# A change to a kernel

A Trainium2 kernel in Tile. Each change is traced through the code before it is run; then its result is given, and at the end why.

## The inputs

From the reference program:

~~~python
D_MODEL = 2048
BATCH = 1
SEQ = 256
DEPTH = 1
MLA_HEADS = 8
MLA_NOPE = 128
MLA_ROPE = 64
MLA_QK = MLA_NOPE + MLA_ROPE
MLA_V = 128
Q_LORA = 512
KV_LORA = 256
ROPE_THETA = 10000.0
Q_BLOCK = 128
ML_HEADS = 8
ML_DQK = 128
ML_DV = 128
ML_CONV = 4
ML_CHUNK = 64
F_BIAS_LO = 3.0
F_BIAS_HI = 6.0
MLA_W = MLA_HEADS * MLA_V
ML_W = ML_HEADS * ML_DV
N_GROUPS = 4
EXP_PER_GROUP = 8
N_EXPERTS = N_GROUPS * EXP_PER_GROUP
TOP_K = 2
D_FF_EXPERT = 512
EPS = 1e-6
IN_SIZES = (Q_LORA, KV_LORA, MLA_ROPE, 2 * ML_HEADS * ML_DQK, ML_HEADS * ML_DV, ML_W, ML_HEADS, ML_HEADS, D_MODEL, D_MODEL)
IN_COLS = Q_LORA + KV_LORA + MLA_ROPE + 2 * ML_HEADS * ML_DQK + ML_HEADS * ML_DV + ML_W + 2 * ML_HEADS + 2 * D_MODEL
kernel_name = "hybrid_mla_mlstm_hmoe_adaln"
~~~

The reference program's inputs, by name, type and shape:

~~~text
x: float32 [1, 256, 2048]
c: float32 [1, 2048]
positions: int32 [1, 256]
w_ada: float32 [1, 2048, 12288]
b_ada: float32 [1, 12288]
norm_mix_g: float32 [1, 2048]
w_in: float32 [1, 2048, 9040]
q_a_norm_g: float32 [1, 512]
w_uq: float32 [1, 512, 1536]
kv_a_norm_g: float32 [1, 256]
w_ukv: float32 [1, 256, 2048]
q_norm_g: float32 [1, 192]
k_norm_g: float32 [1, 192]
conv_w: float32 [1, 4, 2048]
conv_b: float32 [1, 2048]
b_mlstm_gates: float32 [1, 2, 8]
mlstm_norm_g: float32 [1, 1024]
w_proj_a: float32 [1, 1024, 2048]
w_proj_b: float32 [1, 1024, 2048]
w_out: float32 [1, 2048, 2048]
norm_ffn_g: float32 [1, 2048]
w_group: float32 [1, 2048, 4]
b_group: float32 [1, 4]
w_router: float32 [1, 2048, 32]
b_router: float32 [1, 32]
w_gate_e: float32 [1, 32, 2048, 512]
w_up_e: float32 [1, 32, 2048, 512]
w_down_e: float32 [1, 32, 512, 2048]
~~~

## The kernel

This version passes the check below. Parts that the changes do not touch are left out, as marked.

~~~python
from contextlib import ExitStack
import numpy as np
import concourse.bass as bass
import concourse.tile as tile
from concourse import mybir
from concourse._compat import with_exitstack
F32 = mybir.dt.float32
F32R = mybir.dt.float32r
I32 = mybir.dt.int32
U32 = mybir.dt.uint32
AF = mybir.ActivationFunctionType
ALU = mybir.AluOpType
AX = mybir.AxisListType
PSUM = bass.MemoryType.PSUM
P = 128
T = 256
D = 2048
KT = D // P
H = 8
EPS = 1e-6
# ... lines 21 to 41 stand in the diff
ADA_SKIP = 12
HEAD_N = 7 + HEAD_QK
WHOLE = 8
def _slots(*spec):
    out, n = {}, 0
    for name, w in spec:
        out[name] = slice(n, n + w)
        n += w
    return out, n
COLS, NCOLS = _slots(("b_ada", 96), ("mix_g", 16), ("qa_g", 4), ("kva_g", 2), ("qn_g", 1), ("qr_g", 1), ("kn_g", 1),
                     ("kr_g", 1), ("conv_w", 64), ("conv_b", 16), ("ml_g", 8), ("ffn_g", 16), ("gate_b", 16),
                     ("route_b", 36), ("inv", 1), ("cond", 16))
CONST, NCONST = _slots(("ident", 128), ("ustrict", 128), ("iota1", 128), ("giota", 32), ("eiota", 32),
                       ("ltmask", 32), ("static", 32), ("ecol", 1), ("scol", 1))
MASKS, NMASKS = _slots(("causal", 128), ("mask_st", 384), ("upper", 256), ("rot", 128), ("dup", 128), ("sel8", 64), ("sel2", 8))
DENSE = 0
HEAVY = [("dense", 0)]
LIGHT = [("stack", r, 4) for r in (3, 7, 11)] + [("stack", 1, 2)] + [("stack", r, 4) for r in (15, 19, 23)]
LAST = ("stack", 27, 4)
@with_exitstack
# ... lines 62 to 68 stand in the diff
    big = ctx.enter_context(tc.tile_pool(name="big", bufs=9))
    w4 = ctx.enter_context(tc.tile_pool(name="w4", bufs=W4))
    gx = ctx.enter_context(tc.tile_pool(name="gx", bufs=8))
    def bank(name):
# ... lines 73 to 78 stand in the diff
        return x.rearrange("p a t -> p (a t)")
    def by2(x):
        return x.rearrange("p (a t) -> p a t", t=T)
    xs = keep.tile([P, KT, T], F32, name="xs")
    cols = keep.tile([P, NCOLS], F32, name="cols")
    const = keep.tile([P, NCONST], F32, name="const")
    mod = keep.tile([P, 96], F32, name="mod")
    gs = keep.tile([P, 2, KT], F32, name="gs")
# ... lines 87 to 96 left out
    def con(name, a=0, b=None, p1=P):
        s = CONST[name]
        return const[:p1, s.start + a:(s.stop if b is None else s.start + b)]
    ident = con("ident")
    crow = u8("crow")
    nc.sync.dma_start(crow[0:1], c)
    for i in range(2):
        nc.sync.dma_start(xs[:, 8 * i:8 * i + 8], xT[:, 8 * i:8 * i + 8])
# ... lines 105 to 107 left out
    cond = u8("cond")
    for i in range(4):
        s = slice(i * 512, (i + 1) * 512)
        b = bank("cb")
        pe.matmul(b, ones[0:1], crow[0:1, s], start=True, stop=True)
        act.activation(cond[:, s], b, AF.Silu)
    pool.memset(lg, NEG)
    vec.tensor_scalar(bada1, col("b_ada", 0, 96), 1.0, None, op0=ALU.add)
    def ada(i):
        raw = u8("raw")
        nc.sync.dma_start(raw, w_ada[i])
        vec.scalar_tensor_tensor(raw, raw, 1.0, cond, op0=ALU.mult, op1=ALU.mult, accum_out=mod[:, i:i + 1])
    def ada_bias(a, b):
        vec.tensor_tensor(mod[:, a:b], mod[:, a:b], col("b_ada", a, b - a), op=ALU.add)
    def ada_gain(which, k0, k1, base, g):
        s = slice(base + k0, base + k1)
        if k1 - k0 == 1:
            vec.tensor_scalar(gs[:, which, k0:k1], mod[:, s], bada1[:, s], col(g, k0), op0=ALU.add, op1=ALU.mult)
        else:
            vec.tensor_tensor(gs[:, which, k0:k1], mod[:, s], bada1[:, s], op=ALU.add)
            vec.tensor_tensor(gs[:, which, k0:k1], gs[:, which, k0:k1], col(g, k0, k1 - k0), op=ALU.mult)
# ... lines 129 to 134 stand in the diff
    masks = a1.tile([P, NMASKS], F32, name="masks")
    def msk(name, a=0, b=None, p1=P):
        s = MASKS[name]
        return masks[:p1, s.start + a:(s.stop if b is None else s.start + b)]
# ... lines 139 to 145 stand in the diff
        return by2(t2(name, dt))
    def split(raw):
        n = raw.shape[-1]
        both = w8("whl", F32R)
        hi, lo = both[:, :n], both[:, 1024:1024 + n]
        keep = tc.keep_in_program_order if pinned else lambda x: x
        keep(act.activation(hi, raw, AF.Copy))
        keep(vec.tensor_tensor(lo, raw, hi.bitcast(F32), op=ALU.subtract))
        return hi, lo
    pinned = []
    def split_act(src, name, make=None):
        hi, lo = [make(name + x, "tx" + x, F32R) if make else pair(name + x, F32R) for x in "hl"]
        act.activation(hi, src, AF.Copy)
        vec.tensor_tensor(lo, src, hi.bitcast(F32), op=ALU.subtract)
        return hi, lo
    def mm3(out, wh, wl, xh, xl, first, last):
        pe.matmul(out, wh, xh, start=first, stop=False)
        pe.matmul(out, wh, xl, start=False, stop=False)
        pe.matmul(out, wl, xh, start=False, stop=last)
    ssum = bank("ssum")
    for i in range(8):
        sq = pair("sq")
        act.activation(sq, xs[:, 2 * i:2 * i + 2], AF.Square)
        for j in range(2):
            pe.matmul(ssum[:, :T], ones, sq[:, j], start=i + j == 0, stop=i + j == 8)
    rstd = t2("rstd")
    rsqrt(rstd[:, :T], ssum[:, :T], D)
    hh = [u8("hh", F32R).rearrange("p (k t) -> p k t", t=T) for _ in range(2)]
    hl = [u8("hl", F32R).rearrange("p (k t) -> p k t", t=T) for _ in range(2)]
# ... lines 175 to 179 left out
    ada_done = {47: lambda: ada_bias(32, 48), 79: lambda: ada_gain(1, 0, KT, 64, "ffn_g"),
                63: lambda: ada_bias(48, 64), 95: lambda: ada_bias(80, 96)}
    side, pend = [], []
    ticks, headless = [0], [False, 0]
    def step():
        while side:
            try:
                next(side[0])
                return
            except StopIteration:
                side.pop(0)
    def tick():
# ... lines 192 to 195 left out
        if headless[1] > ADA_SKIP and rest_ada and (ticks[0] * ADA_NUM) // ADA_DEN > ((ticks[0] - 1) * ADA_NUM) // ADA_DEN:
            i = rest_ada.pop(0)
            ada(i)
            ada_done.get(i, lambda: None)()
    def emit():
        w, fn, after = pend.pop(0)
# ... lines 202 to 205 left out
    def push(raw, fn, after=None):
        pend.append((split(raw), fn, after))
        if len(pend) > 1:
            emit()
    def flush():
        while pend:
            emit()
    def load(src):
        raw = u8("raw")
        nc.sync.dma_start(raw, src)
        return raw
    def push_block(raw, out, kt, xh, xl, after=None):
        for h in range(kt // 8):
            def fn(wh, wl, h=h):
                for k in range(8):
                    n = h * 8 + k
                    s = slice(k * P, (k + 1) * P)
                    mm3(out, wh[:, s], wl[:, s], xh(n), xl(n), n == 0, n == kt - 1)
            push(raw[:, h * 1024:(h + 1) * 1024], fn, after if h == kt // 8 - 1 else None)
    def evac(src, name, gain=None):
        t = t2(name)
        if gain:
            act.activation(t, src, AF.Identity, scale=col(gain))
        else:
            act.activation(t, src, AF.Copy)
        return by2(t)
    def square(src):
        t = t2("sq")
        act.activation(t, src, AF.Square)
        return by2(t)
    hb = [bank("hb") for _ in range((HEAD_N + 1) // 2)]
    hblk = [hb[i // 2][:, (i % 2) * T:(i % 2 + 1) * T] for i in range(HEAD_N)]
    part = {}
    def half_pair(src, half, after):
        raw = load(src[half])
        b = bank("hp")
        for i in range(2):
            push_block(raw[:, i * 1024:(i + 1) * 1024], b[:, i * T:(i + 1) * T], 8, lambda k: hhk(k + 8 * half),
                       lambda k: hlk(k + 8 * half), (lambda: after(b)) if i else None)
    def v_half(nh, half, after):
        vb = [bank("vb") for _ in range(2)]
        for g in range(2):
            raw = load(w_mlv[nh, 2 * half + g])
            for q in range(2):
                def fn(wh, wl, n0=g * 4 + q * 2):
                    for j in range(2):
                        n = n0 + j
                        k = n + 8 * half
                        ns = slice(j * 512, j * 512 + 512)
                        for tt in range(2):
                            ts = slice(tt * P, (tt + 1) * P)
                            pe.matmul(vb[tt], hhk(k)[:, ts], wh[:, ns], start=n == 0, stop=False)
                            pe.matmul(vb[tt], hlk(k)[:, ts], wh[:, ns], start=False, stop=False)
                            pe.matmul(vb[tt], hhk(k)[:, ts], wl[:, ns], start=False, stop=n == 7)
                push(raw[:, q * 1024:(q + 1) * 1024], fn, (lambda: after(vb)) if g == 1 and q == 1 else None)
            yield
# ... lines 262 to 268 stand in the diff
        def after(bs):
            for key, b in zip(keys, bs if isinstance(bs, list) else [bs]):
                vec.tensor_tensor(part[key], b, part[key], op=ALU.add)
            if then:
                then()
        return after
    def first_halves():
        for i in range(6):
            half_pair(w_half[i], 0, keep_part(("qk", i)))
            yield
        for nh in range(2):
            yield from v_half(nh, 0, keep_part(("v", nh, 0), ("v", nh, 1)))
# ... lines 281 to 283 left out
    trig = t2("trig")
    cs, sn = trig[:, :T], trig[:, T:]
    def rope_tables():
        pi = a2.tile([P, T], I32, name="pi", tag="t2")
        nc.sync.dma_start(pi, pos.to_broadcast([P, T]))
        pf = t2("pf")
# ... lines 290 to 292 left out
        kq, uq = t2("kq"), t2("uq")
# ... lines 294 to 302 left out
    cq, sqc, ckv, nar, qk = [], [], [], [], [None] * 8
    def conv(i, src):
        if qk[i // 2] is None:
            qk[i // 2] = pairx("qk", "txh")
        t = qk[i // 2]
        y = t[:, i % 2]
        act.activation(y, src, AF.Identity, bias=col("conv_b", i), scale=col("conv_w", 48 + i))
        for s in (1, 2, 3):
            vec.scalar_tensor_tensor(y[:, s:], src[:, :T - s], col("conv_w", 16 * (3 - s) + i), y[:, s:],
# ... lines 312 to 314 left out
    def head_out():
        cq.extend(evac(hb[i], "cq") for i in range(2))
        ckv.append(evac(hb[2], "ckv"))
        nar.append(t2("nar"))
        act.activation(nar[0][:, :T], hblk[6], AF.Copy)
        sqc.extend(square(hb[i]) for i in range(3))
        yield
        tc.keep_in_program_order(act.activation(trig, trig, AF.Sin))
# ... lines 323 to 345 left out
        for i, (src, g, rr) in enumerate(((cq[0], "qa_g", r[:, :T]), (cq[1], "qa_g", r[:, :T]), (ckv[0], "kva_g", r[:, T:]))):
# ... lines 347 to 352 left out
    vv, kro = [], []
# ... lines 354 to 381 left out
        if which not in stat:
# ... lines 383 to 396 left out
    def q_gemm():
        for ch in (2, 0, 1):
            raw = load(w_uq[ch])
            for half in range(2):
                b = bank("qb")
                def fn(wh, wl, b=b):
                    for j in range(2):
                        for k in range(4):
                            s = slice(j * 512 + k * P, j * 512 + (k + 1) * P)
                            xh, xl = cn[k // 2]
# ... lines 407 to 417 left out
    def k_rope():
        kb = bank("kb")
        pe.matmul(kb[:, :T], msk("dup", p1=64), nar[0][0:64, :T], start=True, stop=True)
        kd = t2("kd")
        vec.tensor_scalar(kd[:, :T], kb[:, :T], col("kr_g"), None, op0=ALU.mult)
        act.activation(kd[:, T:], kb[:, :T], AF.Square)
        kro.append(None)
        kro.append(kd[:, T:])
# ... lines 426 to 429 left out
    def qk_scale():
        rqf = rq.rearrange("p a h -> p (a h)")
        act.activation(rqf, stat["q"][:, 0:16], AF.Sqrt, bias=epsc, scale=1.0 / 192)
        row = a2.tile([8, T], F32, name="rrow", tag="t2")
        act.activation(row, stat["k"][:8, :T], AF.Sqrt, bias=epsc[:8], scale=1.0 / 192)
        vec.reciprocal(rqf, rqf)
        vec.tensor_scalar(rqf, rqf, SC, None, op0=ALU.mult)
        vec.reciprocal(row, row)
        yield
        act.activation(sel2, msk("sel2", p1=40), AF.Copy)
# ... lines 440 to 452 left out
    def kv_gemm():
        xh, xl = cn[2]
        raw = load(w_ukv[0])
        for half in range(2):
            bs = [bank("kb") for _ in range(2)]
            def fn(wh, wl, bs=bs):
                for i in range(4):
                    for k in range(2):
                        s = slice(i * 256 + k * P, i * 256 + (k + 1) * P)
                        mm3(bs[i // 2][:, (i % 2) * T:(i % 2 + 1) * T], wh[:, s], wl[:, s], xh[:, k], xl[:, k], k == 0, k == 1)
            def after(bs=bs, half=half):
                for i in range(2):
                    s = square(bs[i])
                    kn[2 * half + i] = evac(bs[i], "kn", "kn_g")
                    side.append(head_stat("k", 2 * half + i, s, kro[1]))
            push(raw[:, half * 1024:(half + 1) * 1024], fn, after)
        raw = load(w_ukv[1])
        for nh in range(2):
            vb = [bank("vb") for _ in range(2)]
            def fn(wh, wl, vb=vb):
                for k in range(2):
                    ns = slice(k * 512, k * 512 + 512)
                    for tt in range(2):
                        ts = slice(tt * P, (tt + 1) * P)
                        pe.matmul(vb[tt], xh[:, k, ts], wh[:, ns], start=k == 0, stop=False)
                        pe.matmul(vb[tt], xl[:, k, ts], wh[:, ns], start=False, stop=False)
                        pe.matmul(vb[tt], xh[:, k, ts], wl[:, ns], start=False, stop=k == 1)
# ... lines 480 to 486 stand in the diff
            push(raw[:, nh * 1024:(nh + 1) * 1024], fn, after)
    def vslice(v, st, h):
        return v[h // 4][st][:, (h % 4) * P:(h % 4 + 1) * P]
    oT = [None] * 4
    def score(out, h, ts, ns):
        pr = h // 2
        pe.matmul(out, qn[pr][:, h % 2, ts], kn[pr][:, h % 2, ns], start=True, stop=False)
        pe.matmul(out, qr[pr // 2][:, pr % 2, ts], kr[pr][:, h % 2, ns], start=False, stop=True)
    def softmax(s, h0, nh, w, tt):
        sv = s.rearrange("p (h w) -> p h w", w=w)
        mx = a1.tile([P, 8], F32, name="mx", bufs=4)
        vec.tensor_reduce(mx[:, :nh], sv, axis=AX.X, op=ALU.max)
        vec.scalar_tensor_tensor(mx[:, :nh], mx[:, :nh], -1.0, rq[:, tt, h0:h0 + nh], op0=ALU.mult, op1=ALU.mult)
        for h in range(nh):
            act.activation(sv[:, h], sv[:, h], AF.Exp, bias=mx[:, h:h + 1], scale=rq[:, tt, h0 + h:h0 + h + 1],
                           accum_out=mx[:, 4 + h:5 + h])
        vec.reciprocal(mx[:, 4:4 + nh], mx[:, 4:4 + nh])
        vec.tensor_tensor(sv, sv, mx[:, 4:4 + nh, None].to_broadcast([P, nh, w]), op=ALU.mult)
        return sv
    def attend():
        for quad in range(2):
            sb = bank("sb")
            for i in range(4):
                score(sb[:, i * P:(i + 1) * P], quad * 4 + i, slice(0, P), slice(0, P))
            s = t2("sm")
            vec.tensor_tensor(s.rearrange("p (h w) -> p h w", w=P), sb.rearrange("p (h w) -> p h w", w=P),
                              msk("causal")[:, None, :].to_broadcast([P, 4, P]), op=ALU.add)
# ... lines 514 to 516 left out
            for pr in range(2):
                hp = quad * 2 + pr
                sb = bank("sb")
                for i in range(2):
                    score(sb[:, i * T:(i + 1) * T], hp * 2 + i, slice(P, T), slice(0, T))
                s = t2("sm")
                sv, bv = by2(s), by2(sb)
                act.activation(sv[:, :, 0:P], bv[:, :, 0:P], AF.Copy)
                vec.tensor_tensor(sv[:, :, P:T], bv[:, :, P:T], msk("causal")[:, None, :].to_broadcast([P, 2, P]), op=ALU.add)
                p1.append(softmax(s, hp * 2, 2, T, 1))
                yield
            yield
            for pr in range(2):
                hp = quad * 2 + pr
                pts = []
                for i in range(2):
# ... lines 533 to 536 left out
                    pt = t2("pt")
                    act.activation(pt[:, :384], pb[:, :384], AF.Copy)
                    pts.append(pt)
                yield
                ob = bank("ob")
                for i in range(2):
                    h = hp * 2 + i
                    pt = pts[i]
                    pe.matmul(ob[:, i * T:(i + 1) * T], vslice(vv, 0, h), pt[:, :T], start=True, stop=False)
# ... lines 546 to 550 left out
        for nh in range(2):
# ... lines 552 to 556 left out
    def ml_gates():
        li = a1.tile([P, 2, 8], F32, name="li")
        lf = a1.tile([P, 6, 16], F32, name="lf")
        gb = bank("gb")
# ... lines 561 to 563 left out
        gv = gb.rearrange("p (a c) -> p a c", c=P)
# ... lines 565 to 572 left out
        vec.tensor_scalar(u, e, 1.0, None, op0=ALU.add)
# ... lines 574 to 576 left out
        vec.tensor_tensor(d, d, u, op=ALU.mult)
        vec.tensor_tensor(l, l, d, op=ALU.subtract)
        vec.tensor_scalar(f, f, 0.0, None, op0=ALU.min)
        vec.tensor_tensor(nlf, l, f, op=ALU.subtract)
# ... lines 581 to 598 left out
        sc = [a2.tile([8, 384], F32, name=f"sc{i}", tag="t2") for i in range(2)]
# ... lines 600 to 619 left out
    def ml_heads():
        acol, m = ml["acol"], ml["m"]
        db = bank("db")
        for h in range(H):
# ... lines 624 to 630 left out
            dd = t2("dd")
# ... lines 632 to 647 left out
        dn = a2.tile([8, T], F32, name="dn", tag="t2")
# ... lines 649 to 651 left out
        dn = split_rows(dn)
# ... lines 653 to 677 left out
    def wide_gemm(srcs, name, xh, xl, after):
        bs = [bank(name) for _ in range(2)]
        last = 4 * len(srcs) - 1
        for g, src in enumerate(srcs):
            raw = load(src)
            for q in range(2):
# ... lines 684 to 691 left out
                push(raw[:, q * 1024:(q + 1) * 1024], fn, (lambda: after(bs)) if 4 * g + 2 * q + 1 == last else None)
    firsts, n_first = first_halves(), 0
    for k in range(KT):
        ada(16 + k)
        ada(k)
        raw = u8("raw")[:, :HEAD_N * P]
        nc.sync.dma_start(raw, w_head[k])
# ... lines 699 to 702 left out
        if k == KT - 1:
# ... lines 704 to 706 left out
        hp = t2("hp")
        vec.scalar_tensor_tensor(hp[:, :T], xs[:, k], gs[:, 0, k:k + 1], rstd[:, :T], op0=ALU.mult, op1=ALU.mult)
        if k < WHOLE:
            h = hp[:, T:]
            act.activation(h, hp[:, :T], AF.Identity, bias=mod[:, k:k + 1])
            for j in range(HEAD_N):
                pe.matmul(hblk[j], raw[:, j * P:(j + 1) * P], h, start=k == 0 and j % 2 == 0, stop=False)
            act.activation(hhk(k), h, AF.Copy)
            vec.tensor_tensor(hlk(k), h, hhk(k).bitcast(F32), op=ALU.subtract)
# ... lines 716 to 718 left out
        act.activation(hhk(k), hp[:, :T], AF.Identity, bias=mod[:, k:k + 1])
        vec.scalar_tensor_tensor(hlk(k), hp[:, :T], mod[:, k:k + 1], hhk(k).bitcast(F32), op0=ALU.add, op1=ALU.subtract)
        for j0, j1 in ((0, 6), (6, HEAD_N)):
            def fn(wh, wl, j0=j0, j1=j1, k=k):
                for j in range(j0, j1):
                    s = slice((j - j0) * P, (j - j0 + 1) * P)
                    mm3(hblk[j], wh[:, s], wl[:, s], hhk(k), hlk(k), k == 0 and j % 2 == 0,
                        k == KT - 1 and (j % 2 == 1 or j == HEAD_N - 1))
            push(raw[:, j0 * P:j1 * P], fn, after_head if k == KT - 1 and j1 == HEAD_N else None)
        while n_first < 14 * (k - 7) // 8:
            next(firsts)
            n_first += 1
    for _ in firsts:
        pass
    for i in range(6):
        half_pair(w_half[i], 1, add_part(("qk", i), then=lambda i=i: side.append(conv_pair(i))))
# ... lines 735 to 738 left out
    side += [qk_scale(), ml_gates(), attend()]
    def gate_out(pr):
        def then():
            so[pr] = part["o", pr]
            act.activation(so[pr], so[pr], AF.Sigmoid)
        return add_part(("o", pr), then=then)
    for pr in range(4):
        half_pair(w_half[6 + pr], 1, gate_out(pr))
    flush()
    side.append(ml_heads())
    mixed, gated, mxs = [None] * 4, [None] * 4, [None] * 8
# ... lines 750 to 756 stand in the diff
    def turn_over(nh):
        for j in range(2):
            b = bank("mt")
            for i in range(2):
                for tt in range(2):
                    o = i * T + tt * P
                    pe.transpose(b[:, o:o + P], gated[nh][tt][:, (2 * j + i) * P:(2 * j + i + 1) * P], ident)
            mxs[2 * nh + j] = split_act(by2(b), "mx")
    def proj(i):
        nh = i % 4
        src, w = (oT, w_pa) if i < 4 else (hm, w_pb)
        def after(bs):
            store = mixed if i < 4 else gated
            for tt in range(2):
                t = store[nh][tt]
                vec.tensor_tensor(t, bs[tt], t, op=ALU.mult)
                if i >= 4:
                    vec.tensor_tensor(t, t, mixed[nh][tt], op=ALU.add)
            if i >= 4:
                turn_over(nh)
        if nh == 0:
            while src[3] is None:
                step()
        wide_gemm([w[nh, g] for g in range(2)], "pjb", pick(src, 0), pick(src, 1), after)
    for i in range(8 + GATE_AHEAD):
        if i < 8:
            gate(i)
        if i >= GATE_AHEAD:
            proj(i - GATE_AHEAD)
    def slab(e, w, ch):
        return w[bass.ds(e, 1), ch].rearrange("a p k -> p (a k)")
    def expert_slab(r, w, ch):
# ... lines 789 to 820 stand in the diff
            else:
                cw = bank("cw")
                pe.matmul(cw[:, :T], sel_w(), weights(), start=True, stop=True)
                wt = s2("wt")
                act.activation(wt[:, :T], cw[:, :T], AF.Copy)
            for f in range(4):
                g, dst = gb[f][:, :T], at[f // 2][:, (f % 2) * T:(f % 2 + 1) * T]
                bc = bias[:, 4 * u + f:4 * u + f + 1]
                y = wt[:, T:] if u else dst
                act.activation(bc, gb[f][:, T:T + 1], AF.Copy)
                vec.tensor_tensor(y, g, rstd2, op=ALU.mult)
                if u == 0:
                    act.activation(dst, y, AF.Silu, bias=bc)
# ... lines 834 to 866 stand in the diff
    nc.scalar.dma_start(wr, w_rt)
    accs = t2("accs")
# ... lines 869 to 887 stand in the diff
    for n in range(KT):
        b = bank("wo")
        def after(b=b, n=n):
            vec.scalar_tensor_tensor(xs[:, n], b[:, :T], mod[:, 32 + n:33 + n], xs[:, n], op0=ALU.mult, op1=ALU.add)
            sq = t2("sq") if n else accs
# ... lines 893 to 917 stand in the diff
    rsqrt(rstd2, sb2[:, :T], D)
# ... lines 919 to 925 stand in the diff
    vec.tensor_scalar(lsb, lsb, lcol, None, op0=ALU.add)
    tb = bank("tb")
    for tt in range(2):
        for i, x in ((0, lsb), (2, rstd2[:36])):
# ... lines 930 to 966 stand in the diff
            for tt in range(2):
                for i in range(4):
                    pe.transpose(rb[tt][:, i * P:(i + 1) * P], xs[:, 4 * q + i, tt * P:(tt + 1) * P], ident)
            s = slice(q * 512, (q + 1) * 512)
            keep = tc.keep_in_program_order if pinned else lambda x: x
            keep(act.activation(xr[0][:, s], rb[0], AF.Copy))
            keep(vec.tensor_copy(xr[1][:, s], rb[1]))
            yield
    R = {}
    def router():
        tv = tb[:, 0:T].rearrange("p (a c) -> p a c", c=P)
        rb = col("route_b", 0, 36)
        vec.tensor_tensor(lg[:, :, 0:4], tv[:, :, 0:4], rb[:, None, 0:4].to_broadcast([P, 2, 4]), op=ALU.add)
        vec.tensor_tensor(lg[:, :, 8:40], tv[:, :, 4:36], rb[:, None, 4:36].to_broadcast([P, 2, 32]), op=ALU.add)
        rcol = small("rcol", [P, 2])
        act.activation(rcol, tb[:, T:].rearrange("p (a c) -> p a c", c=P)[:, :, 0], AF.Copy)
        R["rcol"] = rcol
        work = s2("work")
        parts, n = [], 0
        for shape in ((2, 2, 32), (2, 32), (2, 32), (2, 32), (2, 2, 8), (2, 2, 8), (2, 8), (2, 8)):
            w = int(np.prod(shape))
            pat = "p (a b c) -> p a b c" if len(shape) == 3 else "p (a b) -> p a b"
            parts.append(work[:, n:n + w].rearrange(pat, **dict(zip("abc", shape))))
# ... lines 990 to 1015 left out
        rank = small("rank", [32, 1])
        perm = small("perm", [32, 32])
# ... lines 1018 to 1020 left out
        vec.scalar_tensor_tensor(rk[:, 32:64], cnt[:, 0:32], cnt[:, 32:33], rk[:, 0:32], op0=ALU.is_gt, op1=ALU.add,
                                 accum_out=rank)
        vec.tensor_scalar(perm, con("eiota", p1=32), rank, None, op0=ALU.is_equal)
# ... lines 1024 to 1055 left out
        qT = small("qT", [32, 2, T])
# ... lines 1057 to 1069 left out
        R.update(qs=qs, qT=qT, perm=perm)
# ... lines 1071 to 1074 left out
        vec.tensor_scalar(cap, rank, 3.0, 32.0, op0=ALU.is_lt, op1=ALU.mult)
# ... lines 1076 to 1089 left out
        R.update(spill=spill, permo=permo)
        yield
    reg = {}
    def expert(r):
        if r not in reg:
            reg[r] = nc.sync.value_load(R["order"][0:1, r:r + 1], min_val=0, max_val=NE - 1)
        return reg[r]
    routed = {}
    def used(r):
        if r not in routed:
            routed[r] = nc.sync.value_load(R["order"][0:1, 32 + r:33 + r], min_val=0, max_val=2 * T) != 0
        return routed[r]
    def store(i):
        nc.sync.dma_start(outT[:, 4 * i:4 * i + 4], xs[:, 4 * i:4 * i + 4])
    def accumulate(d, src):
        vec.scalar_tensor_tensor(xs[:, d], src, mod[:, 80 + d:81 + d], xs[:, d], op0=ALU.mult, op1=ALU.add)
    def prep(r0, E):
        C = P // E
        qs = R["qs"]
        G = s2("G")
        gt = [G[:, tt * P:(tt + 1) * P] for tt in range(2)]
        gw = [G[:, T + tt * P:T + (tt + 1) * P] for tt in range(2)]
        for tt in range(2):
            g3 = gt[tt].rearrange("p (e s) -> p e s", e=E)
            vec.tensor_tensor(g3, qs[:, 0, tt, r0:r0 + E, None].to_broadcast([P, E, C]),
                              con("iota1", 0, C)[:, None, :].to_broadcast([P, E, C]), op=ALU.is_equal)
            vec.tensor_tensor(gw[tt].rearrange("p (e s) -> p e s", e=E), g3,
                              qs[:, 1, tt, r0:r0 + E, None].to_broadcast([P, E, C]), op=ALU.mult)
            vec.tensor_scalar(gt[tt], gt[tt], R["rcol"][:, tt:tt + 1], None, op0=ALU.mult)
        cb = bank("cb")
        for tt in range(2):
            pe.transpose(cb[:, tt * P:(tt + 1) * P], gw[tt], ident)
        gT = s2("gT", F32R)
        wc = mo.tile([P, 1], F32, name="wc", bufs=3)
        vec.tensor_reduce(wc, cb[:, :T], axis=AX.X, op=ALU.add)
        vec.tensor_scalar(gT[:, :T], cb[:, :T], 0.0, None, op0=ALU.is_gt)
        xg = u8("xg")
        for q in range(4):
            b = bank("xb")
            for i in range(4):
                k = 4 * q + i
                for tt in range(2):
                    pe.matmul(b[:, i * P:(i + 1) * P], xr[tt][:, k * P:(k + 1) * P], gt[tt], start=tt == 0, stop=tt == 1)
            dst = xg[:, q * 512:(q + 1) * 512]
            for i in range(4):
                k, ks = 4 * q + i, slice(i * P, (i + 1) * P)
                if i % 2:
                    vec.tensor_scalar(dst[:, ks], b[:, ks], gs[:, 1, k:k + 1], mod[:, 48 + k:49 + k], op0=ALU.mult, op1=ALU.add)
                else:
                    act.activation(dst[:, ks], b[:, ks], AF.Identity, bias=mod[:, 48 + k:49 + k], scale=gs[:, 1, k:k + 1])
        return xg, gT, wc
    pre = {}
    def together(calls):
        head = calls[-1]()
        with tc.issue_after(head.ins):
            for call in calls[:-1]:
                call()
    def stack(r0, E, last):
        C = P // E
        xg, gT, wc = pre[r0]
        ranks = range(r0, r0 + E)
        gu = [bank("gu") for _ in range(2)]
        def packed(out, x, k, ws, cut, first, stop):
            def one(j):
                return lambda: pe.matmul(out[j * C:(j + 1) * C, :], x[:, k * P + j * C:k * P + (j + 1) * C], ws[j][:, cut],
                                         start=first, stop=stop)
            return [one(j) for j in range(E)]
        for m in range(8):
            ch = 4 * (m % 2) + m // 2
            u, k0 = ch // 4, 4 * (ch % 4)
            ws = [fetch_used(expert_slab(n, w_gu, ch), n) for n in ranks]
            calls = []
            for i in range(4):
                k = k0 + i
                calls.append(packed(gu[u], xg, k, ws, slice(i * 512, (i + 1) * 512), k == 0, k == KT - 1))
# ... lines 1165 to 1169 left out
        s = s2("s")
        act.activation(s, gu[0], AF.Silu)
        vec.scalar_tensor_tensor(s, gu[1], wc, s, op0=ALU.mult, op1=ALU.mult)
# ... lines 1173 to 1176 left out
        aT = s2("aT")
        act.activation(aT, ab, AF.Copy)
        def finish(ch, yb, parts=1):
            yh, yl = s2("yh", F32R), s2("yl", F32R)
            for i in range(parts):
                s = slice(i * 512 // parts, (i + 1) * 512 // parts)
                act.activation(yh[:, s], yb[:, s], AF.Copy)
                vec.tensor_tensor(yl[:, s], yb[:, s], yh[:, s].bitcast(F32), op=ALU.subtract)
            return ch, yh, yl
        def combine(ch, yh, yl):
            for pr in range(2):
                ob = bank("ob")
                for i in range(2):
                    ds_ = slice((2 * pr + i) * P, (2 * pr + i + 1) * P)
                    o = ob[:, i * T:(i + 1) * T]
                    pe.matmul(o, yh[:, ds_], gT[:, :T], start=True, stop=False)
                    pe.matmul(o, yl[:, ds_], gT[:, :T], start=False, stop=True)
                for i in range(2):
                    accumulate(4 * ch + 2 * pr + i, ob[:, i * T:(i + 1) * T])
# ... lines 1196 to 1202 stand in the diff
            together(calls[0])
            for group in calls[1:3]:
                for call in group:
                    call()
            if final:
                for n, slot in zip(ranks, ws):
                    nc.sync.dma_start(slot[:, 3 * 512:], expert_slab(n, w_dn, ch)[:, 3 * 512:], cond=used(n))
                combine(*done)
                done = None
# ... lines 1212 to 1215 left out
            if done:
                combine(*done)
            done = finish(ch, yb, 2 if final else 1)
            if final:
                assert streams[0] is None
                for i in range(3):
                    store(i)
            yield E
        combine(*done)
        if last:
            store(3)
    route, tiles = router(), x1_rows()
    for what in FIRST:
# ... lines 1229 to 1235 stand in the diff
        pass
    pinned.clear()
# ... lines 1238 to 1244 stand in the diff
        for i in range(-1 if gen else 0, len(units)):
            if i >= 0:
                if not ready(units[i]):
                    pre[units[i][1]] = prep(*units[i][1:])
                gen = unit(units[i])
            for what in gen:
                if what != "act":
                    yield what
                else:
                    if i + 1 < len(units) and not ready(units[i + 1]):
                        pre[units[i + 1][1]] = prep(*units[i + 1][1:])
                    yield "act"
# ... lines 1257 to 1264 stand in the diff
            i = 1 - i
        got = next(streams[i], None)
        if got == "act":
# ... lines 1268 to 1279 stand in the diff
            for _ in stream([LAST]):
                pass
            for k in range(4):
                store(k)
        n_spill = nc.values_load(R["spill"][0:1, 32:33], min_val=0, max_val=NE - 1)
        with tc.For_i(0, n_spill, 1) as i:
# ... lines 1286 to 1299 stand in the diff
_TWO_PI = 2.0 * np.pi
C1 = 6.28125
C2 = float(np.float32(np.floor((_TWO_PI - C1) * 2.0 ** 21) / 2.0 ** 21))
C3 = float(np.float32(_TWO_PI - C1 - C2))
def _constants():
    k = np.zeros((P, NCONST), np.float32)
    m = np.zeros((P, NMASKS), np.float32)
# ... lines 1307 to 1332 left out
    st = np.where(e == DENSE, -1.0e6, 0.0)
# ... lines 1334 to 1337 left out
def _layout(v):
# ... lines 1339 to 1347 left out
    part = [w_in[:, o[i]:o[i + 1]] for i in range(10)]
    cq, ckv, kpe, mqk, mlv, mlo, mi, mf, ga, gb = part
    gap = np.zeros((D, 24), w_in.dtype)
    head = np.concatenate([cq, ckv, kpe, mi, gap, mf, gap, mqk[:, :P * HEAD_QK]], 1).reshape(KT, P, HEAD_N * P)
# ... lines 1352 to 1356 left out
    blk = np.concatenate([wide(ga), wide(gb)], 0)
# ... lines 1358 to 1365 left out
    gu = np.concatenate([f("w_gate_e")[0], f("w_up_e")[0]], 2)
    gu = gu.reshape(NE, 4, 4, P, 2, 512).transpose(0, 4, 1, 3, 2, 5).reshape(NE, 8, P, 2048)
    dn = f("w_down_e")[0].reshape(NE, 4, P, 4, 512).transpose(0, 3, 2, 1, 4).reshape(NE, 4, P, 2048)
# ... lines 1369 to 1409 left out
def kernel(**inputs):
# ... lines 1411 to 1413 left out
    arrays, args = {}, []
    for name, a in _layout(inputs).items():
        a = np.ascontiguousarray(a)
        arrays[f"in_{name}_dram"] = a
        args.append(nc.dram_tensor(f"in_{name}_dram", a.shape, mybir.dt.from_np(a.dtype), kind="ExternalInput").ap())
    args.append(nc.dram_tensor("out_0_dram", (P, KT, T), F32, kind="ExternalOutput").ap())
# ... lines 1420 to 1424 left out
~~~

## The check

Each version is built for the chip and then run in the instruction-level simulator with its race detector on. The run must end, and the outputs must be finite and agree with the reference within bounds. A version can fail by a data race, a semaphore race, a deadlock, NaN or inf, wrong values, a read of memory that it has not written, or a refusal by the build. The simulator fills memory that was never written with NaN and refuses most reads of bytes that still belong to an earlier tile. Tile gives a tile its slot at its first write; tiles of one tag take their slots in the order in which the code first writes them, while other ready work may be reordered; a deadlock over slots is found when the kernel is built. The race detector takes semaphore waits and drains, with what follows from them, as order. Queue order serves between TensorE's matmuls and transposes, except in the row-tile case below; on another engine it does not order a compute instruction's write after an earlier compute instruction's read, whatever the distance. It also counts as data races, when nothing orders them, two engines on one PSUM bank and 32-partition quadrant, reads included; two matmuls from different row tiles of one tiling mode into one bank and quadrant; and two Pool instructions in which different Q7 cores both read or both write the same 16 partitions, the cores being counted from each operand's start partition. A wait on an engine's compute instruction covers its earlier compute instructions. Most reads of SBUF or PSUM bytes last written under another tensor's name are refused, padding included.

## Change 1, to the kernel above

~~~diff
--- before.py
+++ after.py
@@ -21,21 +21,16 @@
 NE = 32
 NEG = -1.0e30
 HEAD_QK = 4
-A2_BUFS = 25
+A2_BUFS = 21
 B2 = 10
-SKIP = [0, 1]
-BIG2 = 4
-FIRST_RING = 6
+SKIP = [1, 2]
+BIG2 = 3
+FOR_XG = (0, 7)
 EARLY = (1, 1)
-AHEAD2 = 6
-AHEAD_B = 2
-TURN0 = 0
+BEFORE = 6
 FIRST = "prrrtrtrtrtr"
-HTURN = [1, 1]
 HEAVY_SHARE = 0.2
 W4 = 3
-AHEAD = 6
-AH0 = 0
 ADA_NUM = 2.9
 ADA_DEN = 7
 GATE_AHEAD = 4
@@ -62,7 +57,17 @@
 def decoder_layer_kernel(ctx, tc, xT, c, pos, cols_d, const_d, mask_d, w_ada, w_head, w_half, w_blk, w_mlv, w_pa, w_pb, w_out,
                          w_uq, w_ukv, w_rt, w_gu, w_dn, outT):
     nc = tc.nc
-    act, vec, pe, pool = nc.scalar, nc.vector, nc.tensor, nc.gpsimd
+    act, vec, pool = nc.scalar, nc.vector, nc.gpsimd
+    in_order = []
+    class pe:
+        @staticmethod
+        def matmul(*args, **kw):
+            ins = nc.tensor.matmul(*args, **kw)
+            return tc.keep_in_program_order(ins) if in_order else ins
+        @staticmethod
+        def transpose(*args, **kw):
+            ins = nc.tensor.transpose(*args, **kw)
+            return tc.keep_in_program_order(ins) if in_order else ins
     ctx.enter_context(tc.manual_schedule(engines={mybir.EngineType.SP}))
     keep = ctx.enter_context(tc.tile_pool(name="keep", bufs=1))
     psum = ctx.enter_context(tc.tile_pool(name="psum", bufs=8, space=PSUM))
@@ -73,6 +78,9 @@
         return psum.tile([P, 512], F32, name=name, tag="bank")
     def u8(name, dt=F32):
         return big.tile([P, 2048], dt, name=name, tag="u8")
+    def v8(name, dt=F32):
+        return late[0].tile([P, 2048], dt, name=name, tag="u8b")
+    late = []
     def w8(name, dt=F32):
         return w4.tile([P, 2048], dt, name=name, tag="w8")
     def flat(x):
@@ -129,6 +137,9 @@
     def rsqrt(out, ssum, n):
         act.activation(out, ssum, AF.Ln, bias=epsc, scale=1.0 / n)
         act.activation(out, out, AF.Exp, scale=-0.5)
+    heads = ExitStack()
+    gl = heads.enter_context(tc.tile_pool(name="gl", bufs=8, side="right"))
+    gv = heads.enter_context(tc.tile_pool(name="gv", bufs=4, side="right"))
     phase_a = ExitStack()
     a1 = phase_a.enter_context(tc.tile_pool(name="a1", bufs=1))
     a2 = phase_a.enter_context(tc.tile_pool(name="a2", bufs=A2_BUFS))
@@ -139,7 +150,7 @@
     def t2(name, dt=F32):
         return a2.tile([P, 512], dt, name=name, tag="t2")
     def tx(name, which, dt=F32):
-        return gx.tile([P, 516], dt, name=name, tag=which)
+        return (gl if which == "txl" else gx).tile([P, 516], dt, name=name, tag=which)
     def pairx(name, which, dt=F32):
         return by2(tx(name, which, dt)[:, :512])
     def pair(name, dt=F32):
@@ -262,7 +273,12 @@
     def keep_part(*keys):
         def after(bs):
             for key, b in zip(keys, bs if isinstance(bs, list) else [bs]):
-                part[key] = t2("part") if key[0] == "qk" else tx("part", "txl")[:, :512]
+                if key[0] != "qk":
+                    part[key] = tx("part", "txl")[:, :512]
+                elif key[1] < 4:
+                    part[key] = gv.tile([P, 512], F32, name="part", tag="vv")
+                else:
+                    part[key] = t2("part")
                 act.activation(part[key], b, AF.Copy)
         return after
     def add_part(*keys, then=None):
@@ -480,7 +496,7 @@
             def after(vb=vb):
                 row = []
                 for tt in range(2):
-                    v = t2("vv")
+                    v = gv.tile([P, 512], F32, name="vv", tag="vv")
                     act.activation(v, vb[tt], AF.Copy)
                     row.append(v)
                 vv.append(row)
@@ -750,7 +766,7 @@
     def gate(i):
         store, nh = (mixed, i) if i < 4 else (gated, i - 4)
         def after(bs):
-            store[nh] = [t2("mx") for _ in range(2)]
+            store[nh] = [t2("mx") if i < 4 else gv.tile([P, 512], F32, name="gx", tag="vv") for _ in range(2)]
             for s, b in zip(store[nh], bs):
                 act.activation(s, b, AF.Sigmoid)
         wide_gemm([w_blk[i, g] for g in range(4)], "ga", hhk, hlk, after)
@@ -789,32 +805,22 @@
         return slab(expert(r), w, ch)
     def load_expert(e, w, ch):
         if isinstance(e, int):
-            n = ch + (0 if w is w_gu else 8)
-            return ahead[n] if n < len(ahead) else fetch(w[e, ch])
+            return ahead[ch + (0 if w is w_gu else 8)]
         return fetch(slab(e, w, ch))
-    def ahead1(gen):
-        prev = None
-        for item in gen:
-            if prev is not None:
-                yield prev
-            prev = item
-        yield prev
-    def dense(e, sel_w, weights, xh, xl):
-        W = T + 2
-        def gu(u):
+    def dense(e, sel_w, weights, xg, freed=lambda: None):
+        W = T + 1
+        for u in range(2):
+            gb = [bank("gu") for _ in range(4)]
             for ch in range(4):
                 raw = load_expert(e(), w_gu, 4 * u + ch)
-                for a in range(2):
-                    yield 4 * ch + 2 * a, split(raw[:, a * 1024:(a + 1) * 1024])
-        for u in range(2):
-            gb = [bank("gu") for _ in range(4)]
-            for k0, (wh, wl) in ahead1(gu(u)):
-                for k in (k0, k0 + 1):
+                for i in range(4):
+                    k = 4 * ch + i
                     for f in range(4):
-                        s = slice((k - k0) * 512 + f * P, (k - k0) * 512 + (f + 1) * P)
-                        mm3(gb[f][:, :W], wh[:, s], wl[:, s], xh[k // 2][:, k % 2, :W], xl[k // 2][:, k % 2, :W],
-                            k == 0, k == KT - 1)
-                yield 0.5
+                        pe.matmul(gb[f][:, :W], raw[:, i * 512 + f * P:i * 512 + (f + 1) * P], xg[k // 2][:, k % 2, :W],
+                                  start=k == 0, stop=k == KT - 1)
+                    if i == 3:
+                        freed()
+                    yield 0.25
             if u == 0:
                 at = [s2("at") for _ in range(2)]
                 bias = mo.tile([P, 8], F32, name="bias", bufs=2)
@@ -834,33 +840,24 @@
                 else:
                     vec.scalar_tensor_tensor(dst, y, bc, dst, op0=ALU.add, op1=ALU.mult)
                     vec.tensor_tensor(dst, dst, wt[:, :T], op=ALU.mult)
-        for f2 in range(2):
-            t = at[f2]
-            th, tl = s2("ath", F32R), s2("atl", F32R)
-            act.activation(th, t, AF.Copy)
-            vec.tensor_tensor(tl, t, th.bitcast(F32), op=ALU.subtract)
-            at[f2] = (th, tl)
         yield "act"
-        def dn():
-            for ch in range(4):
-                raw = load_expert(e(), w_dn, ch)
-                for a in range(2):
-                    yield 2 * ch + a, split(raw[:, a * 1024:(a + 1) * 1024])
-        for n, (wh, wl) in ahead1(dn()):
-            if n % 2 == 0:
-                bs = [bank("dd") for _ in range(2)]
-            for d in range(4):
-                o = bs[d // 2][:, (d % 2) * T:(d % 2 + 1) * T]
-                for j in range(2):
-                    f = (n % 2) * 2 + j
-                    s = slice(j * 512 + d * P, j * 512 + (d + 1) * P)
-                    fs = slice(j * T, (j + 1) * T)
-                    mm3(o, wh[:, s], wl[:, s], at[n % 2][0][:, fs], at[n % 2][1][:, fs], f == 0 and d % 2 == 0,
-                        f == 3 and d % 2 == 1)
-            if n % 2:
+        for ch in range(4):
+            raw = load_expert(e(), w_dn, ch)
+            bs = [bank("dd") for _ in range(2)]
+            for f in range(4):
                 for d in range(4):
-                    accumulate(2 * (n - 1) + d, bs[d // 2][:, (d % 2) * T:(d % 2 + 1) * T])
-            yield 0.5
+                    pe.matmul(bs[d // 2][:, (d % 2) * T:(d % 2 + 1) * T], raw[:, f * 512 + d * P:f * 512 + (d + 1) * P],
+                              at[f // 2][:, (f % 2) * T:(f % 2 + 1) * T], start=f == 0 and d % 2 == 0,
+                              stop=f == 3 and d % 2 == 1)
+                if f == 3:
+                    freed()
+                    for d in range(4):
+                        accumulate(4 * ch + d, bs[d // 2][:, (d % 2) * T:(d % 2 + 1) * T])
+                yield 0.25
+    heads.close()
+    right = ctx.enter_context(tc.tile_pool(name="right", bufs=3, side="right", reuse_waits="tile"))
+    def x8(name, dt=F32):
+        return right.tile([P, 2048], dt, name=name, tag="x8")
     while len(rest_ada) > 16:
         tick()
     wr = a1.tile([P, KT * 36], F32, name="wr")
@@ -869,19 +866,19 @@
     lb = bank("lb")
     last = {}
     ahead = []
-    def prefetch(how=load):
+    KINDS = [u8] * 3 + [x8] * 3 + [u8] * 6
+    def prefetch(make=u8):
         n = len(ahead)
-        ahead.append(how(w_gu[DENSE, n] if n < 8 else w_dn[DENSE, n - 8]))
-    xgh, xgl = [], []
-    def split_ffn(n, x, xg):
+        ahead.append(make("raw"))
+        nc.sync.dma_start(ahead[n], w_gu[DENSE, n] if n < 8 else w_dn[DENSE, n - 8])
+    xgs = []
+    def scaled(n, x):
+        if n % 2 == 0:
+            xgs.append(tx("xg", "txh").rearrange("p (k t) -> p k t", t=T + 2))
+        xg = xgs[-1][:, n % 2]
         vec.tensor_scalar(xg[:, :T], x[:, :T], gs[:, 1, n:n + 1], None, op0=ALU.mult)
-        pool.tensor_copy(xg[:, T:T + 2], mod[:, 48 + n:49 + n].to_broadcast([P, 2]))
-        if n % 2 == 0:
-            xgh.append(tx("xgh", "txh", F32R).rearrange("p (k t) -> p k t", t=T + 2))
-            xgl.append(tx("xgl", "txl", F32R).rearrange("p (k t) -> p k t", t=T + 2))
-        hi, lo = [x[-1][:, n % 2, :T + 2] for x in (xgh, xgl)]
-        act.activation(hi, xg[:, :T + 2], AF.Copy)
-        vec.tensor_tensor(lo, xg[:, :T + 2], hi.bitcast(F32), op=ALU.subtract)
+        pool.tensor_copy(xg[:, T:T + 1], mod[:, 48 + n:49 + n])
+        return xg
     def logit(n, xg):
         yield
         pe.matmul(lb[:36, :T + 1], wr[:, n * 36:(n + 1) * 36], xg[:, :T + 1], start=n == 0, stop=n == KT - 1)
@@ -893,25 +890,29 @@
             act.activation(sq[:, :T], xs[:, n], AF.Square)
             if 0 < n < KT - 1:
                 pool.tensor_tensor(accs[:, :T], accs[:, :T], sq[:, :T], op=ALU.add)
-            xg = t2("xg")
-            split_ffn(n, xs[:, n], xg)
             last[0] = sq
-            side.append(logit(n, xg))
+            side.append(logit(n, scaled(n, xs[:, n])))
             if n == KT - 4:
                 tc.keep_in_program_order(act.activation(warm, epsc, AF.Ln))
         push_block(load(w_out[n]), b[:, :T], KT, pick(mxs, 0), pick(mxs, 1), after)
-        if n >= KT - AHEAD + AH0:
-            prefetch()
+        if n >= KT - 9:
+            prefetch(KINDS[n - KT + 9])
     flush()
     first = dense(lambda: DENSE, lambda: con("ident", DENSE, DENSE + 1, p1=32).to_broadcast([32, P]),
-                  lambda: R["qT"][:, 1], xgh, xgl)
+                  lambda: R["qT"][:, 1], xgs, lambda: freed())
     while rest_ada:
         tick()
-    while len(ahead) < AHEAD2:
-        prefetch()
-    started = 0.0
+    while len(ahead) < 12:
+        prefetch(KINDS[len(ahead)])
+    through = [0]
+    ring = [w8] * W4 + [v8] * (BIG2 - 2)
+    def freed():
+        i = through[0]
+        through[0] += 1; print("freed", i)
+        if i not in FOR_XG:
+            ring.append(KINDS[i])
     for _ in range(EARLY[0]):
-        started += next(first)
+        next(first)
     sb2 = bank("ss2")
     pe.matmul(sb2[:, :T], ones, accs[:, :T], start=True, stop=False)
     pe.matmul(sb2[:, :T], ones, last[0][:, :T], start=False, stop=True)
@@ -919,7 +920,7 @@
     while side:
         step()
     for _ in range(EARLY[1]):
-        started += next(first)
+        next(first)
     act.activation(lcol, lb[:36, T:T + 1], AF.Copy)
     lsb = t2("lsb")[:36, :T]
     vec.tensor_tensor(lsb, lb[:36, :T], rstd2[:36], op=ALU.mult)
@@ -930,37 +931,33 @@
             pe.transpose(tb[:, (i + tt) * P:(i + tt) * P + 36], x[:, tt * P:(tt + 1) * P], con("ident", 0, 36, p1=36))
     phase_a.close()
     mo = ctx.enter_context(tc.tile_pool(name="mo", bufs=1, reuse_waits="tile"))
-    big2 = ctx.enter_context(tc.tile_pool(name="big2", bufs=BIG2, reuse_waits="tile"))
+    late.append(ctx.enter_context(tc.tile_pool(name="big2", bufs=BIG2, reuse_waits="tile")))
     b2 = ctx.enter_context(tc.tile_pool(name="b2", bufs=B2, reuse_waits="tile"))
     def s2(name, dt=F32):
         return b2.tile([P, 512], dt, name=name, tag="t2b")
-    def v8(name, dt=F32):
-        return big2.tile([P, 2048], dt, name=name, tag="u8b")
-    turn = [TURN0] + HTURN
     def fetch(src):
-        turn[0] += 1
-        raw = v8("rawb") if (turn[0] * turn[1]) // turn[2] > ((turn[0] - 1) * turn[1]) // turn[2] else u8("raw")
+        raw = v8("rawb")
         nc.sync.dma_start(raw, src)
         return raw
-    ring = []
-    room, borrowed = [u8] * FIRST_RING, []
+    borrowed = []
     def fetch_used(src, rank, cut=None):
-        if room:
-            make = room.pop(0)
-            ring.append(make("ring"))
+        slot = ring.pop(0)
+        new = slot in (u8, v8, w8, x8)
+        if new:
+            make, slot = slot, slot("ring")
             if make is not u8:
-                borrowed.append(ring[-1])
-            nc.sync.dma_start(ring[-1], src)
-            return ring[-1]
-        ring.append(ring.pop(0))
-        s = slice(0, cut)
-        nc.sync.dma_start(ring[-1][:, s], src[:, s], cond=used(rank))
-        return ring[-1]
+                borrowed.append(slot)
+        ring.append(slot)
+        if new:
+            assert cut is None
+            zz = nc.sync.dma_start(slot, src); print("dma", zz.ins.name, make.__name__, rank)
+        else:
+            s = slice(0, cut)
+            nc.sync.dma_start(slot[:, s], src[:, s], cond=used(rank))
+        return slot
     def small(name, shape, dt=F32):
         return mo.tile(shape, dt, name=name)
     xr = [v8("xr") for _ in range(2)]
-    for _ in range(AHEAD_B):
-        prefetch(fetch)
     def x1_rows():
         for q in range(4):
             rb = [bank("rb") for _ in range(2)]
@@ -1196,7 +1193,6 @@
         done = None
         for ch in range(4):
             final = last and ch == 3
-            assert not (final and room)
             ws = [fetch_used(expert_slab(n, w_dn, ch), n, 3 * 512 if final else None) for n in ranks]
             yb = bank("yb")
             calls = [packed(yb, aT, f, ws, slice(f * 512, (f + 1) * 512), f == 0, f == 3) for f in range(4)]
@@ -1229,7 +1225,7 @@
         if what == "p":
             pinned.append(1)
         elif what == "f":
-            started += next(first)
+            next(first)
         else:
             next(route if what == "r" else tiles, None)
     for _ in (*route, *tiles):
@@ -1238,7 +1234,7 @@
     def unit(u):
         if u[0] == "dense":
             r = u[1]
-            return dense(lambda: expert(r), lambda: R["perm"][:, r:r + 1].to_broadcast([32, P]), lambda: R["qT"][:, 1], xgh, xgl)
+            return dense(lambda: expert(r), lambda: R["perm"][:, r:r + 1].to_broadcast([32, P]), lambda: R["qT"][:, 1], xgs)
         return stack(u[1], u[2], u is LIGHT[-1])
     def stream(units, gen=None):
         ready = lambda u: u[0] == "dense" or u[1] in pre
@@ -1257,8 +1253,12 @@
     heavy, light = stream(HEAVY, first), stream(LIGHT)
     n_light = 12.0 * sum(u[2] for u in LIGHT)
     n_heavy = HEAVY_SHARE * n_light
-    streams, total, done = [heavy, light], (n_heavy, n_light), [started, 0.0]
-    forced, later = [], [v8] * 2 + [w8] * W4
+    for _ in range(BEFORE):
+        next(first)
+    pre[LIGHT[0][1]] = prep(*LIGHT[0][1:])
+    in_order.append(1)
+    streams, total, done = [heavy, light], (n_heavy, n_light), [0.0, 0.0]
+    forced = []
     while any(streams):
         i = forced.pop(0) if forced else int(done[0] / total[0] > done[1] / total[1])
         if not streams[i]:
@@ -1268,12 +1268,10 @@
             forced = [1 - i] * SKIP[i]
         elif got:
             done[i] += got
-            if i == 1 and done[1] == 4 * FIRST_RING / 2:
-                room.append(u8)
-            if not streams[0] and later:
-                room.append(later.pop(0))
         else:
             streams[i] = None
+        if not streams[0]:
+            in_order.clear()
     ring[:] = [slot for slot in ring if not any(slot is b for b in borrowed)]
     with tc.If(nc.values_load(R["spill"][0:1, 33:34], min_val=0, max_val=2 * T + NE) != 0):
         with tc.If(nc.values_load(R["order"][0:1, 32 + LAST[1]:33 + LAST[1]], min_val=0, max_val=2 * T) != 0):
@@ -1286,14 +1284,13 @@
             e = nc.sync.value_load(R["spill"][0:1, bass.ds(i, 1)], min_val=0, max_val=NE - 1)
             which = s2("which")[:32, :P]
             vec.tensor_copy(which, R["permo"][:, bass.ds(i, 1)].to_broadcast([32, P]))
-            del xgh[:], xgl[:]
+            del xgs[:]
             for k in range(KT):
                 tb = bank("tb")
                 for tt in range(2):
                     pe.transpose(tb[:, tt * P:(tt + 1) * P], xr[tt][:, k * P:(k + 1) * P], ident)
-                xg = s2("xg")
-                split_ffn(k, tb, xg)
-            for _ in dense(lambda: e, lambda: which, lambda: R["qT"][:, 0], xgh, xgl):
+                scaled(k, tb)
+            for _ in dense(lambda: e, lambda: which, lambda: R["qT"][:, 0], xgs):
                 pass
             for k in range(4):
                 store(k)
~~~

### Trace

1. The hunks, in diff order.
 - Constants: `A2_BUFS` 25→21, `SKIP = [1, 2]`, `BIG2` 4→3, new `FOR_XG = (0, 7)` and `BEFORE = 6`; ring and turn constants go.
 - `class pe` wraps matmul and transpose, pinning PE order while `in_order` is non-empty.
 - `v8` moves up and draws on `late[0]`, tag `u8b`.
 - Right-side pools `gl` (8 × [P,516]) and `gv` (4 × [P,512], tag `vv`) appear; `txl`, four qk parts, `vv` and the second gates move there.
 - `dense` drops the hi/lo splits, takes `xg` and calls `freed`.
 - `heads.close()`, then pool `right` with 3 slots of `x8`.
 - Prefetch grows to 12 tiles by `KINDS`; `scaled` replaces `split_ffn`.
 - `ring` starts as `[w8] * W4 + [v8] * (BIG2 - 2)`; `freed` appends kinds.
 - `fetch` always uses `v8`; `fetch_used` makes a tile when it pops a kind.
 - Stream loop: six steps of `first`, an early `prep`, then `in_order`.
 - Spill loop: `scaled(k, tb)`.

2. Space. Phase A: `a2` loses 4 × 2048 = 8192 B and `gv` adds 8192 B; `gl` takes over what `gx` held as `txl`. The net is about zero. Later, `right` is 24576 B where `gl` plus `gv` held 16640 + 8192 = 24832 B. `big2` loses 8192 B, and the 24576 B of `right` replaces the 16640 B of `txl`, so the sum goes down by 256 B. Space holds.

3. Are the new operands written and legal? `scaled` writes `xg[:, :T]` and column T. `dense` reads `W = T + 1` = 257 columns and `logit` reads `:T + 1`. Column T+1 stays unwritten and unread. `raw` and `xg` are both F32, and 257 fp32 columns fit one 2 KiB bank. The Pool copy goes from SBUF to SBUF. The down projection starts a bank at f=0, d even; d odd finds its bits clear and overwrites, which is the PSUM idiom the Trainium skill gives for groups at disjoint columns. Values look right.

4. Does `gv` with four slots jam on the gates? Gates 4 to 7 write eight `gx` tiles before `proj(4)` is traced. Gate 6 must wait for `gated[0]`, whose last readers are the transposes in `turn_over(0)`. Gates 6 and 7 then hold 4 banks, and `proj(4)` needs 2 plus one or two for `mt`, which fits 8. ACT and PE are not pinned there, so later ready work can go ahead. How many banks `ml_heads` needs at once lies in lines left out. Nothing printed closes a cycle here.

5. u8 count. `KINDS` holds 3 + 6 = 9 u8 tiles, and `big` has 9 slots. `cond` and the ada raws are last used before prefetches 9 to 11, because `while rest_ada: tick()` stands in front of them. `EARLY` gives 2 steps and `BEFORE` 6, so k = 0..7 is done: `freed` 0 and 1 have run. Index 0 is in `FOR_XG`, so its slot serves the first `xg`. The ring is then w8, w8, w8, v8, u8.

6. Second `xg`. If each m of `stack` yields E (lines left out), light reaches 32 of 312 when heavy stands at 6.0 of 62.4. That is the 24th further step, k = 31, where `freed` 7 has run. The slot for the second `xg` is therefore accounted for.

7. First trips of the ring. Light m = 0 makes four pops: w8, w8, w8 and v8 become tiles by `slot = slot("ring")`, and `ring.append(slot)` puts them back. m = 1 pops u8 as a new tile, then the three w8 tiles again. Each tile rotates and is reloaded until the last light stack, so the v8 ring tile stays live throughout. Only after the loop does `ring[:] = [... not any(slot is b for b in borrowed)]` drop it.

8. Who else uses tag `u8b`? `BIG2` = 3. `xr = [v8("xr") for _ in range(2)]` takes two slots, read by every `prep` and again in the spill loop. The ring takes the third. Is `fetch` called while these live? `fetch` now reads `raw = v8("rawb")` with no u8 alternative, and `load_expert` calls it whenever `e` is not an int.

9. Does the heavy stream reach that call? `HEAVY = [("dense", 0)]` and `stream(HEAVY, first)` loops over `range(-1 if gen else 0, len(units))`, that is i = -1 and 0. Trip -1 runs `first`, whose weights are in `ahead`. Trip 0 runs `gen = unit(units[i])`, which returns `dense(lambda: expert(r), ...)` with r = 0. `expert(0)` is a loaded register value, so `fetch(slab(e, w, ch))` runs. Rank 0 appears in no light unit (1, 2 and 3 to 26) nor in `LAST` (27 on), so this trip is genuine work.

10. When is it traced? `first` has 40 quarter yields left, 10.0 in all, and heavy is chosen while done[0]/62.4 ≤ done[1]/312. It ends with light near 50 of 312, during the second stack at the latest. The final stack also asserts `streams[0] is None`, so rank 0's twelve fetches lie before the last ring loads.

11. The wait. The first `rawb` DMA needs a `u8b` slot. Two belong to `xr`, needed by later preps. The third is the ring's v8 tile, released only after its last access, in the remaining light stacks. Those accesses include ring DMAs on SP, traced after the `rawb` DMA, and `manual_schedule(engines={mybir.EngineType.SP})` keeps SP in program order. So the `rawb` DMA waits for a release behind itself. Could `rawb` take its slot first? No: the ring's v8 tile is written at light's fourth pop, before rank 0's dense begins, and tiles of one tag are first written in code order.

12. Did the passing code have a line against this? It had `BIG2 = 4` with two spare `u8b` slots, and gave `later = [v8] * 2 + [w8] * W4` to the ring only under `if not streams[0]`, after rank 0. That guard is gone; v8 stands in the ring from the start.

13. Remaining places. `class pe` hands `together` the result of `keep_in_program_order`, which then needs `.ins`; what it returns is not printed. The prints change nothing in the kernel. After the loop the borrowed tiles are dropped, so the spill loop's `fetch` would find a slot.

14. Weighing. The slot cycle on `u8b` is certain on every schedule: three slots, two `xr`, one long-lived ring tile, and a fourth demanded in between. The gate slots of step 4 are only possible trouble, and of the same kind. The forecast is a deadlock over slots, found when the kernel is built.

Verdict before the run: it deadlocks (chance of passing: 5 in 100).

### Result

The version deadlocked.

~~~text
DeadlockException: Deadlock detected!
Tile rawb_7317 (needed by I-7318, InstDMACopy from kernel.py::940) is waiting for a slot of tag 'u8b' of pool 'big2' (bufs=3); all of that tag's slots are held by ring_6565, xr_6279, xr_6280.
If the tiles on a line above must be live at the same time, raise bufs= for their tag or give some of them another tag.
  line 1417, in kernel: with tile.TileContext(nc) as tc:
~~~

## Trying a fix

Steps 7 to 12 found this fault. `rawb_7317`, written by the DMA of I-7318, is the fourth tile wanted from `u8b` (bufs=3), which `xr_6279`, `xr_6280` and `ring_6565` hold. The repair defers the ring's `v8` until the heavy stream ends; printed figures prove no space for a fourth slot.

~~~diff
--- before.py
+++ after.py
@@ -906,5 +906,5 @@
         prefetch(KINDS[len(ahead)])
     through = [0]
-    ring = [w8] * W4 + [v8] * (BIG2 - 2)
+    ring = [w8] * W4
     def freed():
         i = through[0]
@@ -1271,4 +1271,6 @@
         else:
             streams[i] = None
+            if i == 0:
+                ring.extend([v8] * (BIG2 - 2))
         if not streams[0]:
             in_order.clear()
~~~

Rank 0's twelve fetches now pass one after another through the third `u8b` slot, each behind matmuls traced earlier; `v8` joins the ring afterwards. The first light trip still finds four entries, three `w8` and the `u8` of `freed` 1. Space does not change. Near light 50 of 312 the new kind is popped long before the cut loads. The remaining risk is a second deadlock, over PSUM banks or `t2b`, or a race that this one hid. Chance of passing: 70 in 100.

The patched version passed the check.

The run confirms that the deadlock goes once `v8` joins the ring after the heavy stream; the patched version was not run on a chip. That cures the fault. It gives up the ring's `v8` while `first` and rank 0 run, and rank 0's twelve fetches share one slot. The try puts the end of the heavy stream too early: light 50 is about where `first` ends. Rank 0 adds 48 quarter yields, 12.0, so the stream ends at 22.0 of 62.4, with light near 110 of 312 on step 6's assumption about `stack`. That is still before the last light stack and its cut loads. `BIG2 = 3` stays. No second fault showed; whether a fourth slot would fit was not tried.

## Why change 1 failed

The slot rule decides the case, and it comes from the message and the stated slot behaviour: when all slots of a tag are held, a new tile waits for a release, and the build deadlocks if every such release stands behind that wait. A tile that rotates in a ring is held until its last use. The kernel before the change kept the two users of the spare slots apart in time, for its ring got a `v8` only under `if not streams[0] and later`. That the ring's later loads stand behind the waiting DMA on SP is likely, since the message lists only tiles.

On a chip. The build stops while the instructions are being ordered, so no program exists and nothing reaches a chip.

The trace in hindsight. Step 6 is one step off: on its own assumption light passes from 28 to 32 when heavy stands at 5.75, the 23rd further step (k = 30), and the 24th, with `freed` 7, follows. Steps 7 to 11 decided it. The recounts hold: 26 ranks give 312 and 62.4, `first` has 48 quarter yields with 8 taken, leaving 40 or 10.0, and the pools sum to 256 B less. Step 6 rested on left-out yields of `stack`, as it said, and step 11 on the SP order that the message does not spell out. Step 4's doubt about `gv` and step 13's about `class pe` and `.ins` are settled by the patched version, which leaves both unchanged.

To carry over. When a rotating ring takes a slot of a small tag from its start, count every other user of that tag until the last use of the ring's tile, including streams that still fetch a fresh tile. A fresh tile may wait for a slot only if some release does not stand behind it; here `xr`, the ring and rank 0's `fetch` needed four of three.
